# Two-layer gated feed-forward and attention trunk with split-precision matmuls

A Trainium2 kernel in Tile, and a series of changes to it. Each change is traced through the code, then its result is given.

The kernel carries a 256 by 1024 residual in `xr` through four gated feed-forward phases and two mixers, and multiplies by the streamed weights in F32R high and low halves with three matmuls per product. `Stream` loads weight tiles by DMA into three raw slots and splits them on ScalarE and VectorE into four `whi`/`wlo` slots, in the order in which the phases take them. In `ffn` the `turn` closures and `keep` fill the 22 blocks of `hTh` and `hTl`, and `project` accumulates the down projection in PSUM banks. Row pairs named in `MIXED` use seven block products in place of eight, with the sums held in `wxh`, `wxl` and the parts from `mix_rows`. Tile orders accesses through dependencies and slot releases; `begin` runs under `tc.manual_schedule()`.

## The inputs

The reference program's inputs, by name, type and shape:

~~~text
x: float32 [1, 256, 1024]
ffn1_norm: float32 [2, 1024]
ffn1_w_gate: float32 [2, 1024, 2816]
ffn1_w_up: float32 [2, 1024, 2816]
ffn1_w_down: float32 [2, 2816, 1024]
mix_norm: float32 [2, 1024]
ffn2_norm: float32 [2, 1024]
ffn2_w_gate: float32 [2, 1024, 2816]
ffn2_w_up: float32 [2, 1024, 2816]
ffn2_w_down: float32 [2, 2816, 1024]
ab_w_in: float32 [1, 1024, 2560]
ab_v_norm: float32 [1, 4, 128]
ab_w_spatial: float32 [1, 4, 128, 128]
ab_b_spatial: float32 [1, 4, 128]
ab_w_out: float32 [1, 1024, 1024]
c_w_in: float32 [1, 1024, 3072]
c_w_out: float32 [1, 1024, 1024]
final_norm: float32 [1024]
~~~

## The kernel

This version passes the check below.

~~~python
import math
from contextlib import ExitStack
import numpy as np
import concourse.bass as bass
import concourse.tile as tile
from concourse import mybir
from concourse._compat import with_exitstack
F32 = mybir.dt.float32
F32R = mybir.dt.float32r
AF = mybir.ActivationFunctionType
ALU = mybir.AluOpType
S = 256
D = 1024
NT = S // 128
KD = D // 128
FF = 2816
FT = FF // 128
EPS = 1e-6
HD = 64
SCALE = HD ** -0.5
CH = 2048
PATTERNS = ((128, 1), (512, 4), (2048, 16))
RAW, SPL = 3, 4
PAIRS = 3
HEAT = 9
DOWN = [6, 8, 0, 10, 12, 2, 14, 16, 18, 4, 20]
MIXED = (6, 8, 10, 12, 14, 16, 18)
LINE, SHIFT = 64, 16
EDGE, GAP = 56, 8
class Stream:
    def __init__(self, nc, pools):
        self.nc, (self.raw_pool, self.hi_pool, self.lo_pool) = nc, pools
        self.specs, self.raws, self.parts = [], {}, {}
        self.loaded = self.split = self.done = self.next = self.mixes = 0
        self.held = False
    def add(self, src, nk, w, shift=0, pieces=2, mixed=False):
        self.specs.append((src if isinstance(src, tuple) else (src,), nk, w, 4 if len(self.specs) < 2 else 2 if len(self.specs) < 6 else 1, shift,
                           0 if mixed else pieces))
    def load_one(self):
        for _ in self.load_parts():
            pass
    def load_parts(self):
        j = self.loaded
        src, nk, w, cuts, _, _ = self.specs[j]
        raw = self.raw_pool.tile([128, CH], F32, name="raw")
        to = raw[:, : nk * w].rearrange("p (k c) -> p k c", k=nk)
        n = nk // cuts
        c = w // len(src)
        for j, part in enumerate(src):
            part = part.rearrange("(k p) c -> p k c", p=128)
            for i in range(0, nk, n):
                self.nc.sync.dma_start(to[:, i : i + n, j * c : (j + 1) * c], part[:, i : i + n])
                yield
        self.raws[self.loaded] = raw
        self.loaded += 1
    def split_one(self):
        for _ in self.split_parts():
            pass
    def split_parts(self):
        j = self.split
        nc = self.nc
        _, nk, w, _, shift, pieces = self.specs[j]
        n = nk * w
        raw = self.raws.pop(j)
        hi, lo = (p.tile([128, CH + LINE], F32R, name=m)[:, shift : shift + n]
                  for p, m in ((self.hi_pool, "whi"), (self.lo_pool, "wlo")))
        self.parts[j] = tuple(t.rearrange("p (k c) -> p k c", k=nk) for t in (hi, lo))
        if not pieces:
            self.split_mixed(j, raw, hi, lo)
        else:
            h = n // pieces
            for a in range(0, n, h):
                self.split_piece(hi[:, a : a + h], lo[:, a : a + h], raw[:, a : a + h])
                yield
        self.split += 1
    def split_piece(self, hi, lo, raw):
        self.nc.scalar.activation(hi, raw, AF.Copy)
        self.nc.vector.tensor_sub(lo, raw, hi.bitcast(F32))
    def split_mixed(self, j, raw, hi, lo):
        nc = self.nc
        lead = self.homes == 1 and self.mixes % 2 == 0
        self.mixes += 1
        b11, b12, b21, _ = (raw[:, i * 512 : (i + 1) * 512] for i in range(4))
        wx = self.mix_pool.tile([128, 3, 512], F32, name="wx")
        wxh, wxl = (self.mix_pool.tile([128, 3, 512], F32R, name=m, bufs=self.homes) for m in ("wxh", "wxl"))
        nc.vector.tensor_sub(wx[:, :2, :], raw.rearrange("p (a b c) -> p a b c", a=2, b=2)[:, :, 1, :],
                             raw[:, :1024].rearrange("p (a c) -> p a c", a=2))
        if not lead:
            self.split_piece(hi[:, 1024:], lo[:, 1024:], raw[:, 1024:])
        nc.vector.tensor_add(b12, wx[:, 1, :], b11)
        nc.vector.tensor_sub(wx[:, 2, :], b21, b12)
        if lead:
            self.split_piece(wxh, wxl, wx)
            self.split_piece(hi[:, 1024:], lo[:, 1024:], raw[:, 1024:])
        self.split_piece(hi[:, :1024], lo[:, :1024], raw[:, :1024])
        if not lead:
            self.split_piece(wxh, wxl, wx)
        self.parts[j] += (wxh, wxl)
    def pump(self):
        n = len(self.specs)
        while True:
            if self.loaded < n and self.loaded - RAW < self.split:
                self.load_one()
            elif not self.held and self.split < self.loaded and self.split - SPL < self.done:
                self.split_one()
            else:
                break
    def hold(self):
        self.held = True
    def go_on(self):
        self.held = False
        self.pump()
    def take(self):
        self.pump()
        j = self.next
        self.next += 1
        return self.parts[j]
    def take_split(self):
        j = self.next
        self.next += 1
        return self.parts[j]
    def free_split(self):
        self.parts.pop(self.done)
        self.done += 1
    def free(self, n=1):
        for _ in range(n):
            self.parts.pop(self.done)
            self.done += 1
        self.pump()
@with_exitstack
def trunk(ctx: ExitStack, tc: tile.TileContext, a, out):
    nc = tc.nc
    x = a["x"][0]
    cp = ctx.enter_context(tc.tile_pool(name="cp", bufs=1))
    wk = ctx.enter_context(tc.tile_pool(name="wk", bufs=2))
    xp = ctx.enter_context(tc.tile_pool(name="xp", bufs=1))
    raw_pool = ctx.enter_context(tc.tile_pool(name="rawp", bufs=RAW, side="right"))
    ctx.enter_context(tc.tile_pool(name="edge", bufs=1, side="right")).tile([128, EDGE], F32, name="edge")
    hi_pool = ctx.enter_context(tc.tile_pool(name="hip", bufs=SPL, side="right"))
    lo_pool = ctx.enter_context(tc.tile_pool(name="lop", bufs=SPL, side="right"))
    ps = ctx.enter_context(tc.tile_pool(name="ps", bufs=8, space=bass.MemoryType.PSUM))
    def bank():
        return ps.tile([128, 512], F32, name="bank")
    st = Stream(nc, (raw_pool, hi_pool, lo_pool))
    def add_cols(m, c0, w, pieces=2):
        n = CH // w
        for k in range(0, KD, n):
            st.add(m[k * 128 : (k + n) * 128, c0 : c0 + w], n, w, SHIFT if w == 256 else 0,
                   pieces if len(st.specs) > 1 else 4)
    def add_ffn(wg, wu, wd):
        first = 256 if st.specs else 512
        if first == 512:
            for m in (wg, wu):
                add_cols(m, 0, 512)
        else:
            for k in range(0, KD, 4):
                st.add(tuple(m[k * 128 : (k + 4) * 128, :256] for m in (wg, wu)), 4, 512)
        for c in range(first, FF, 256):
            for m in (wg, wu):
                add_cols(m, c, 256)
        add_rows(wd, DOWN, MIXED)
    def add_rows(m, order, mixed=()):
        for k in order:
            st.add(m[k * 128 : (k + 2) * 128, :], 2, D, mixed=k in mixed)
    add_ffn(a["ffn1_w_gate"][0], a["ffn1_w_up"][0], a["ffn1_w_down"][0])
    wab = a["ab_w_in"][0]
    add_cols(wab, 1024, 512)
    add_cols(wab, 2048, 512)
    add_cols(wab, 1536, 256)
    add_cols(wab, 1792, 256)
    for c in range(2):
        add_cols(wab, c * 256, 256)
        add_cols(wab, 512 + c * 256, 256)
    add_rows(a["ab_w_out"][0], (4, 6, 0, 2))
    add_ffn(a["ffn2_w_gate"][0], a["ffn2_w_up"][0], a["ffn2_w_down"][0])
    add_ffn(a["ffn1_w_gate"][1], a["ffn1_w_up"][1], a["ffn1_w_down"][1])
    wc = a["c_w_in"][0]
    add_cols(wc, 2048, 512, 4)
    for c in range(4):
        add_cols(wc, c * 256, 256, 2 if c else 4)
        add_cols(wc, 1024 + c * 256, 256, 2 if c else 4)
    add_cols(wc, 2560, 512)
    add_rows(a["c_w_out"][0], (0, 2, 4, 6), (0, 2))
    add_ffn(a["ffn2_w_gate"][1], a["ffn2_w_up"][1], a["ffn2_w_down"][1])
    def rows(v, n):
        return bass.AP(tensor=v.tensor, offset=v.offset, ap=[[0, 128], [1, n]])
    gT = cp.tile([128, 6 * KD], F32, name="gT")
    xr = [cp.tile([128, D], F32, name=f"x{t}") for t in range(NT)]
    half_neg = cp.tile([128, 8], F32, name="half_neg")
    ident = cp.tile([128, 128], F32, name="ident")
    nc.gpsimd.memset(ident, 1.0)
    nc.gpsimd.affine_select(ident, ident, pattern=[[1, 128]], compare_op=ALU.is_equal, fill=0.0,
                            base=0, channel_multiplier=-1)
    nc.gpsimd.memset(half_neg, -0.5)
    warm = wk.tile([128, 128], F32, name="warm", bufs=1)
    nc.vector.memset(warm, 0.0)
    ones = cp.tile([128, 128], F32, name="ones")
    nc.gpsimd.memset(ones, 1.0)
    gain_of = [(0, 0), (1, 0), (2, 0), (0, 1), (1, 1), (2, 1)]
    def mm3(p, sh, sl, mh, ml, start, stop):
        nc.tensor.matmul(p, sh, mh, start=start, stop=False)
        nc.tensor.matmul(p, sh, ml, start=False, stop=False)
        nc.tensor.matmul(p, sl, mh, start=False, stop=stop)
    def split(hi, lo, src):
        nc.scalar.activation(hi, src, AF.Copy)
        nc.vector.tensor_sub(lo, src, hi.bitcast(F32))
    xT = {}
    def rsqrt(y, m, n):
        nc.gpsimd.tensor_tensor(y, m, half_neg[:, :n], op=ALU.pow)
    pend, rstd = {}, {}
    fg = {}
    def last_gain(sl):
        h = sl.start // 512
        return fg[h][:, sl.start - h * 512 : sl.stop - h * 512]
    class Norm:
        def __init__(self, t, nxt):
            self.t, self.nxt = t, nxt
            self.ss = wk.tile([128, 2], F32, name="ss")
            self.xn = wk.tile([128, D], F32, name="xn")
            pend[t] = self
        def add(self, h, bank, factor):
            sl = slice(h * 512, (h + 1) * 512)
            xs = xr[self.t][:, sl]
            if factor == 1.0:
                return nc.vector.tensor_add(xs, bank, xs)
            else:
                return nc.vector.scalar_tensor_tensor(xs, bank, factor, xs, op0=ALU.mult, op1=ALU.add)
        def square(self, h, engine=nc.scalar):
            sl = slice(h * 512, (h + 1) * 512)
            if engine is nc.vector:
                xs = xr[self.t][:, sl]
                nc.vector.tensor_tensor_reduce(self.xn[:, sl], xs, xs, 1.0 / D, 0.0, op0=ALU.mult, op1=ALU.add,
                                               accum_out=self.ss[:, h : h + 1])
                return
            return nc.scalar.activation(self.xn[:, sl], xr[self.t][:, sl], AF.Square, scale=1.0 / math.sqrt(D),
                                 accum_out=self.ss[:, h : h + 1])
        def root(self):
            m = wk.tile([128, 1], F32, name="ms")
            mean = nc.vector.tensor_scalar(m, self.ss[:, 0:1], self.ss[:, 1:2], EPS, op0=ALU.add, op1=ALU.add)
            y = wk.tile([128, 1], F32, name="rstd", bufs=4)
            rsqrt(y, m, 1)
            rstd[self.t] = y
            return mean
        def last_add(self, q, sl, bank, factor):
            xs = xr[self.t][:, sl]
            nc.vector.scalar_tensor_tensor(xs, bank, factor, xs, op0=ALU.mult, op1=ALU.add)
            if q == 1:
                sl = slice(512, 768)
                xs = xr[self.t][:, sl]
            if q < 2:
                nc.scalar.activation(self.xn[:, sl], xs, AF.Square, scale=1.0 / math.sqrt(D),
                                     accum_out=self.ss[:, q : q + 1])
            else:
                m = wk.tile([128, 1], F32, name="ms")
                nc.vector.tensor_tensor_reduce(self.xn[:, sl], xs, xs, 1.0 / D, self.m, op0=ALU.mult, op1=ALU.add,
                                               accum_out=m)
                rstd[self.t] = wk.tile([128, 1], F32, name="rstd", bufs=4)
                rsqrt(rstd[self.t], m, 1)
            nc.vector.tensor_mul(self.xg[:, sl], xs, last_gain(sl))
            if q == 1:
                self.m = wk.tile([128, 1], F32, name="ms")
                nc.vector.tensor_scalar(self.m, self.ss[:, 0:1], self.ss[:, 1:2], EPS, op0=ALU.add, op1=ALU.add)
        def stats(self):
            self.square(0)
            self.square(1)
            return self.root()
        def scale(self, engines=(nc.scalar, nc.scalar)):
            y = rstd[self.t]
            for h, e in enumerate(engines):
                sl = slice(h * 512, (h + 1) * 512)
                if e is nc.scalar:
                    e.activation(self.xn[:, sl], xr[self.t][:, sl], AF.Copy, scale=y)
                else:
                    e.tensor_scalar(self.xn[:, sl], xr[self.t][:, sl], y, None, op0=ALU.mult)
        def turn(self, engines=(nc.scalar, nc.scalar)):
            self.scale(engines)
            if self.t == 0:
                new_xT()
            self.turn_half(0)
            self.turn_half(1)
        def turn_half(self, h):
            for _ in self.turn_parts(h):
                pass
        def turn_parts(self, h, pairs=False):
            t = self.t
            n, layer = gain_of[self.nxt]
            p = [bank(), bank()]
            for k in range(4):
                c = (h * 4 + k) * 128
                nc.tensor.transpose(p[k // 2][:, k % 2 * 128 : (k % 2 + 1) * 128], self.xn[:, c : c + 128], ident)
            for ks in ((0, 1), (2, 3)) if pairs else ((0,), (1,), (2,), (3,)):
                yield
                args = []
                for k in ks:
                    i, j = divmod(k, 2)
                    kk = h * 4 + k
                    g = gT[:, (n * 2 + layer) * KD + kk : (n * 2 + layer) * KD + kk + 1]
                    args.append((p[i][:, j * 128 : (j + 1) * 128], xT["h"][:, kk, t, :], xT["l"][:, kk, t, :], g))
                for pk, hi, lo, g in args:
                    high = nc.scalar.activation(hi, pk, AF.Copy, scale=g)
                for pk, hi, lo, g in args:
                    low = nc.vector.scalar_tensor_tensor(lo, pk, g, hi.bitcast(F32), op0=ALU.mult, op1=ALU.subtract)
                self.turned = high, low
        def gained(self, h, engine):
            sl = slice(h * 512, (h + 1) * 512)
            engine.tensor_mul(self.xg[:, sl], xr[self.t][:, sl], last_gain(sl))
        def final(self, cut=512):
            y = rstd[self.t]
            for h, sl in enumerate((slice(0, cut), slice(cut, D))):
                if h == 0:
                    nc.scalar.activation(self.xn[:, sl], self.xg[:, sl], AF.Copy, scale=y)
                else:
                    nc.vector.tensor_scalar(self.xn[:, sl], self.xg[:, sl], y, None, op0=ALU.mult)
                (nc.scalar, nc.sync)[h].dma_start(out[0, self.t * 128 : (self.t + 1) * 128, sl], self.xn[:, sl])
    xp.tile([128, GAP], F32, name="gap")
    def new_xT():
        xT["h"] = xp.tile([128, KD, NT, 128], F32R, name="xTh")
        xT["l"] = xp.tile([128, KD, NT, 128], F32R, name="xTl")
    def rowwise(p, t, k0, w, ks):
        for k in ks:
            xh, xl = xT["h"][:, k0 + k, t, :], xT["l"][:, k0 + k, t, :]
            nc.tensor.matmul(p, xh, w[0][:, k, :], start=k0 + k == 0, stop=False)
            nc.tensor.matmul(p, xh, w[1][:, k, :], start=False, stop=False)
            nc.tensor.matmul(p, xl, w[0][:, k, :], start=False, stop=k0 + k == KD - 1)
    def colwise(p, w, c, x=None):
        for k in range(KD):
            cs = slice(c * 128, (c + 1) * 128)
            h, l = w[0][:, k, cs], w[1][:, k, cs]
            xh, xl = [v[:, k] for v in (x or (xT["h"], xT["l"]))]
            nc.tensor.matmul(p, h, xh, start=k == 0, stop=False)
            nc.tensor.matmul(p, h, xl, start=False, stop=False)
            nc.tensor.matmul(p, l, xh, start=False, stop=k == KD - 1)
    def behind(scalar, vector, *steps):
        with tc.issue_after(scalar.ins), tc.issue_after(vector.ins):
            for f in steps:
                f()
    def project(tiles, order, nfinal, factor, nxt, after=None, mixed={}, inside=None):
        th, tl = tiles
        banks = {}
        begun, late = set(), []
        def started(t, h):
            first = (t, h) not in begun
            begun.add((t, h))
            return first
        def mixed_part(k, w):
            i = list(mixed).index(k)
            e = [[v[:, j, :] for v in mixed[k]] for j in range(3)]
            a = [[[v[:, k + j, t, :] for v in tiles] for t in range(NT)] for j in range(2)]
            b = [[[v[:, j, h * 512 : (h + 1) * 512] for v in w[:2]] for h in range(2)] for j in range(2)]
            x = [[v[:, j, :] for v in w[2:]] for j in range(3)]
            own = [((0, 0), a[1][0], b[1][0]), ((0, 1), e[2], b[1][1]), (1, a[0][0], b[0][0]), (6, e[1], b[0][1])]
            sums = [(5, e[0], x[0]), (7, a[0][1], x[1]), ((1, 0), a[1][1], x[2])]
            for n, (key, s, m) in enumerate(own + sums if st.homes == 1 and i % 2 else sums + own):
                single = type(key) is int
                if key not in banks:
                    banks[key] = bank()
                first = i == 0 if single else started(*key)
                mm3(banks[key], *s, *m, first, single and i == len(mixed) - 1)
                if inside:
                    inside((i, n))
            if i < len(mixed) - 1:
                return
            p1, p5, p6, p7 = (banks[j] for j in (1, 5, 6, 7))
            x = [[xr[t][:, h * 512 : (h + 1) * 512] for h in range(2)] for t in range(NT)]
            u = st.mix_pool.tile([128, 3, 512], F32, name="wx")
            def onto(xs, v):
                nc.vector.scalar_tensor_tensor(xs, v, factor, xs, op0=ALU.mult, op1=ALU.add)
            onto(x[0][0], p1)
            nc.scalar.copy(u[:, 0, :], p1)
            nc.vector.tensor_add(u[:, 0, :], p6, u[:, 0, :])
            nc.vector.tensor_add(u[:, 1, :], p5, u[:, 0, :])
            onto(x[0][1], u[:, 1, :])
            def second_rows():
                nc.vector.tensor_add(u[:, 2, :], p7, u[:, 0, :])
                onto(x[1][0], u[:, 2, :])
                nc.vector.tensor_add(u[:, 1, :], p5, u[:, 2, :])
                onto(x[1][1], u[:, 1, :])
            late.append(second_rows)
        def part(t, k, w, kw, hs):
            for h in hs:
                if (t, h) not in banks:
                    banks[t, h] = bank()
            sh, sl = th[:, k, t, :], tl[:, k, t, :]
            last = k == order[-1]
            for h in hs:
                first = started(t, h)
                cs = slice(h * 512, (h + 1) * 512)
                nc.tensor.matmul(banks[t, h], sh, w[0][:, kw, cs], start=first, stop=False)
                nc.tensor.matmul(banks[t, h], sh, w[1][:, kw, cs], start=False, stop=False)
            for h in hs:
                cs = slice(h * 512, (h + 1) * 512)
                nc.tensor.matmul(banks[t, h], sl, w[0][:, kw, cs], start=False, stop=last)
        head = order[: len(order) - nfinal]
        w = None
        for i, k in enumerate(head):
            if i % 2 == 0:
                w = st.take()
            if k in mixed:
                mixed_part(k, w)
            elif k - 1 not in mixed:
                for t in range(NT):
                    part(t, k, w, i % 2, (0, 1))
            if i % 2 == 1:
                st.free()
            if after:
                after(i)
        tail = order[len(order) - nfinal :]
        ws = [st.take() for _ in range(nfinal // 2)]
        last = nxt == 6
        n0, n1 = Norm(0, nxt), Norm(1, nxt)
        if last:
            n0.xg, n1.xg = (st.mix_pool.tile([128, 3, 512], F32R, name=m, bufs=st.homes).rearrange("p j c -> p (j c)")[:, :D].bitcast(F32)
                            for m in ("wxh", "wxl"))
        for h, i in [(h, 2 * c + i) for c in range(2) for h in range(2) for i in range(2)] if after else \
                [(h, i) for h in range(2) for i in range(4)]:
            k = tail[i]
            part(0, k, ws[i // 2], k % 2, (h,))
            if after and h == 0:
                after(len(head) + i)
            if i < 3:
                continue
            n0.add(h, banks[0, h], factor)
            if h == 0 and nxt in (2, 5):
                nc.scalar.activation(wk.tile([128, 1], F32, name="ms"), xr[0][:, :1], AF.Silu)
            if last:
                n0.gained(h, nc.vector)
        if last:
            for f in late:
                f()
        mean = n0.stats()
        with tc.issue_after(mean.ins):
            for f in () if last else late:
                f()
        if last:
            n0.final()
            rest = bank()
            for q, (c0, c1) in enumerate(((0, 512), (512, 768), (768, D))):
                b = rest[:, :256] if q == 2 else banks[1, q]
                for i, k in enumerate(tail):
                    w = [u[:, i % 2, c0:c1] for u in ws[i // 2]]
                    mm3(b[:, : c1 - c0], th[:, k, 1, :], tl[:, k, 1, :], *w, q == 2 and i == 0, k == order[-1])
                n1.last_add(q, slice(c0, D if q else c1), b, factor)
            n1.final(384)
            return
        for c, w in enumerate(ws):
            for h in range(2):
                for i in range(2):
                    part(1, tail[2 * c + i], w, tail[2 * c + i] % 2, (h,))
                    if c == 1 and h == 0 and i == 1:
                        n0.scale()
                        new_xT()
                        n0.turn_half(0)
                    if c == 1 and h == 1 and i == 0:
                        n0.turn_half(1)
                if c == 1:
                    add = n1.add(h, banks[1, h], factor)
                    square = n1.square(h)
        n1.root()
        if nxt == 1:
            behind(square, add, lambda: st.free(2))
    def mix_rows(pool, k, hm, e):
        a11, a21, a12, a22 = (hm[:, i * 128 : (i + 1) * 128] for i in range(4))
        e = e[:, :384].rearrange("p (j c) -> p j c", j=3)
        nc.vector.tensor_add(e[:, 0, :], a21, a22)
        nc.vector.tensor_sub(a21, a11, a21)
        nc.vector.tensor_sub(e[:, 1, :], e[:, 0, :], a11)
        nc.vector.tensor_sub(e[:, 2, :], a12, e[:, 1, :])
        if pool is wk:
            both = wk.tile([128, D], F32, name="xn").bitcast(F32R)
            parts = [both[:, c : c + 384].rearrange("p (j c) -> p j c", j=3) for c in (0, 384)]
        else:
            parts = [pool.tile([128, 3, 128], F32R, name=f"{n}{k}") for n in ("seh", "sel")]
        split(*parts, e)
        return parts
    def heat(n):
        for _ in range(n):
            nc.tensor.matmul(bank()[:, :128], warm, warm, start=True, stop=True)
    def begin(bp, fp, pb):
        xgx = bp.tile([128, KD, S + 8], F32, name="xf")
        xgh, xgl = (bp.tile([128, KD, S], F32R, name=m) for m in ("xgh", "xgl"))
        xf = xgx[:, :, :S]
        def fetch(k, n, engine):
            engine.dma_start(xgx[:, k : k + n, :], a["xt"][:, k : k + n, :])
        fetch(0, 1, nc.sync)
        first = st.load_parts()
        next(first)
        nc.scalar.activation(wk.tile([128, 1], F32, name="ms"), half_neg[:, :1], AF.Copy)
        nc.scalar.dma_start(gT, a["gt"])
        fetch(1, 1, nc.sync)
        next(first)
        fetch(2, 2, nc.sync)
        for _ in first:
            pass
        fetch(4, 2, nc.sync)
        second = st.load_parts()
        next(second)
        next(second)
        fetch(6, 2, nc.sync)
        for _ in second:
            pass
        st.load_one()
        def products(m, w, k0, k):
            for t in range(NT):
                nc.tensor.matmul(pb[t, m], xgh[:, k0 + k, t * 128 : (t + 1) * 128], w[0][:, k, :],
                                 start=k0 + k == 0, stop=False)
            for t in range(NT):
                nc.tensor.matmul(pb[t, m], xgl[:, k0 + k, t * 128 : (t + 1) * 128], w[0][:, k, :],
                                 start=False, stop=False)
            for t in range(NT):
                nc.tensor.matmul(pb[t, m], xgh[:, k0 + k, t * 128 : (t + 1) * 128], w[1][:, k, :],
                                 start=False, stop=k0 + k == KD - 1)
        def part(k):
            g = xgx[:, k, S : S + 1]
            nc.scalar.activation(xgh[:, k, :], xf[:, k, :], AF.Copy, scale=g)
            nc.vector.scalar_tensor_tensor(xgl[:, k, :], xf[:, k, :], g, xgh[:, k, :].bitcast(F32),
                                           op0=ALU.mult, op1=ALU.subtract)
        heat(HEAT)
        for m in range(2):
            for t in range(NT):
                pb[t, m] = bank()
        for i in range(2):
            parts = st.split_parts()
            for k in range(4):
                part(4 * i + k)
                next(parts)
            for _ in parts:
                pass
            st.load_one()
            if i == 0:
                for t in range(NT):
                    nc.sync.dma_start(xr[t], x[t * 128 : (t + 1) * 128, :])
            w = st.take_split()
            for k in range(4):
                products(0, w, 4 * i, k)
            st.free_split()
        for i in range(2):
            st.split_one()
            w = st.take_split()
            for k in range(4):
                products(1, w, 4 * i, k)
            st.free_split()
            st.load_one()
        for t in range(NT):
            pend[t].square(0)
            pend[t].square(1, nc.vector)
            pend[t].root()
        xg = [v.rearrange("p k (t c) -> p k t c", t=NT) for v in (xgh, xgl)]
        rb = bank()
        for t in range(NT):
            dg = bp.tile([128, 128], F32, name="dg", bufs=2)
            nc.vector.tensor_scalar(dg, ident, rstd[t], None, op0=ALU.mult)
            nc.tensor.matmul(rb[:, t * 128 : (t + 1) * 128], ones, dg, start=True, stop=True)
        rs = bp.tile([128, 2, S], F32, name="rs")
        new_xT()
        def normed():
            for k in range(0, KD + 2, 2):
                for i in range(k, min(k + 2, KD)):
                    nc.vector.scalar_tensor_tensor(xf[:, i, :], xf[:, i, :], gT[:, i : i + 1], rs[:, 0, :],
                                                   op0=ALU.mult, op1=ALU.mult)
                if k:
                    xk = xf[:, k - 2 : k, :].rearrange("p k (t c) -> p k t c", t=NT)
                    split(xT["h"][:, k - 2 : k], xT["l"][:, k - 2 : k], xk)
        pair = []
        for _ in range(2):
            st.split_one()
            st.load_one()
        for j in range(2):
            nc.scalar.copy(rs[:, j, :], rb[:, :S])
        normed()
        st.split_one()
        st.load_one()
        for m in range(2):
            w = st.take_split()
            p = bank()
            for j in range(2):
                colwise(p[:, j * S : (j + 1) * S], w, j, xg)
            st.free_split()
            pair.append(p)
        rs = rs.rearrange("p j c -> p (j c)")
        g = bp.tile([128, 512], F32, name="g")
        nc.vector.tensor_mul(g, pair[0], rs)
        sil = fp.tile([128, 512], F32, name="sil", bufs=2)
        nc.scalar.activation(sil, g, AF.Silu)
        nc.vector.tensor_mul(g, sil, pair[1])
        hm = bp.tile([128, 512], F32, name="gh")
        nc.vector.tensor_mul(hm, g, rs)
        return hm
    def ffn(phase, begin=None):
        with ExitStack() as pools:
            fp = pools.enter_context(tc.tile_pool(name="fp", bufs=1))
            hT = [fp.tile([128, FT, NT, 128], F32R, name=n) for n in ("hTh", "hTl")]
            todo = []
            late = 4 if begin else 2
            def gated(pg, pu, r=None):
                n = pg.shape[-1]
                g = fp.tile([128, 512], F32, name="sil", bufs=2)[:, :n]
                hm = fp.tile([128, 512], F32, name="hm", bufs=2)[:, :n]
                if r is None:
                    nc.scalar.activation(g, pg, AF.Silu)
                    nc.vector.tensor_mul(hm, g, pu)
                else:
                    nc.scalar.activation(g, pg, AF.Silu, scale=r)
                    nc.vector.scalar_tensor_tensor(hm, pu, r, g, op0=ALU.mult, op1=ALU.mult)
                return hm
            def finish(t, r=None):
                hm = gated(pb[t, 0], pb[t, 1], r)
                def turn():
                    p = bank()
                    for j in range(late):
                        nc.tensor.transpose(p[:, j * 128 : (j + 1) * 128], hm[:, j * 128 : (j + 1) * 128], ident)
                    split(hT[0][:, :late, t, :], hT[1][:, :late, t, :],
                          p[:, : late * 128].rearrange("p (k c) -> p k c", k=late))
                todo.append(turn)
            def turn_all():
                for f in todo:
                    f()
                todo.clear()
            ws, pb = {}, {}
            def block(t, mid=None):
                p = bank()
                pb[t, 0], pb[t, 1] = p[:, :256], p[:, 256:]
                for i in range(2):
                    if t == 0:
                        ws[i] = st.take()
                    if i and mid:
                        rowwise(p, t, 4, ws[i], range(3))
                        mid()
                    rowwise(p, t, i * 4, ws[i], range(3, 4) if i and mid else range(4))
                    if t == 1:
                        st.free()
            def keep(k, hm):
                split(hT[0][:, k : k + 2], hT[1][:, k : k + 2], hm.rearrange("p (k t c) -> p k t c", k=2, t=NT))
            if begin:
                with tc.tile_pool(name="bp", bufs=1) as bp, tc.manual_schedule():
                    hm = begin(bp, fp, pb)
                    for t in range(NT):
                        finish(t, rstd[t])
                    keep(4, hm)
            else:
                block(0, lambda: pend[1].turn((nc.vector, nc.scalar)))
                behind(*pend[1].turned, lambda: finish(0), lambda: st.free(2))
                block(1)
                finish(1)
            st.mixes, st.homes = 0, 2
            mq = st.mix_pool = pools.enter_context(tc.tile_pool(name="mq", bufs=1))
            mixed = {}
            for k in range(6 if begin else 2, FT, 2):
                ps2 = []
                for _ in range(2):
                    p = bank()
                    w = st.take()
                    for j in range(2):
                        colwise(p[:, j * S : (j + 1) * S], w, j)
                    st.free()
                    ps2.append(p)
                    turn_all()
                hm = gated(*ps2)
                if k in MIXED:
                    mixed[k] = mix_rows(wk if k in MIXED[:2] else mq, k, hm, fp.tile([128, 512], F32, name="sil", bufs=2))
                keep(k, hm)
            if phase == 5:
                for h in range(2):
                    fg[h] = fp.tile([128, 512], F32, name="sil", bufs=2)
                    nc.scalar.dma_start(fg[h], rows(a["final_norm"][h * 512 : (h + 1) * 512], 512))
            project(hT, [k + j for k in DOWN for j in range(2)], 4, 0.5, phase + 1, mixed=mixed)
    def make_attention(mp, mask_cols, nheads, v, mix, engine, mixed={}, seven=()):
        qs, ks, scs, probs, pts = {}, {}, {}, {}, {}
        mask = mp.tile([128, 384], F32, name="mask")
        nc.scalar.dma_start(mask, a["consts"][:, mask_cols])
        def put_q(p, bk):
            qq = mp.tile([128, S + LINE], F32, name="q", bufs=PAIRS)
            qs[p] = qq[:, SHIFT : SHIFT + S]
            nc.scalar.copy(qs[p], bk[:, :S])
        def put_k(p, bk):
            ks[p] = mp.tile([128, S], F32, name="k", bufs=PAIRS)
            nc.vector.tensor_copy(ks[p], bk[:, :S])
        def scores(h):
            p, j = divmod(h, 2)
            for g in (p, p + 1) if h % 4 == 0 else ():
                q, k = qs.pop(g), ks.pop(g)
                scs[g] = bank(), bank()
                for b, (c0, n) in enumerate(((0, 128), (128, 256))):
                    for i in range(2):
                        r = slice(i * 64, i * 64 + 64)
                        nc.tensor.matmul(scs[g][i][:, c0 : c0 + n], q[r, b * 128 : b * 128 + 128], k[r, :n],
                                         start=True, stop=True)
            sc = scs[p][j]
            pr = mp.tile([128, 384], F32, name="pr", bufs=4)
            nm = wk.tile([128, 2], F32, name="nm")
            l = wk.tile([128, 2], F32, name="l")
            for b, (c0, n) in enumerate(((0, 128), (128, 256))):
                cs = slice(c0, c0 + n)
                nc.vector.tensor_tensor_reduce(pr[:, cs], sc[:, cs], mask[:, cs], -SCALE, 3e38,
                                               op0=ALU.add, op1=ALU.min, accum_out=nm[:, b : b + 1])
                nc.scalar.activation(pr[:, cs], pr[:, cs], AF.Exp, bias=nm[:, b : b + 1], scale=-1.0,
                                     accum_out=l[:, b : b + 1])
            rl = wk.tile([128, 2], F32, name="rl")
            nc.vector.reciprocal(rl, l)
            for b, (c0, n) in enumerate(((0, 128), (128, 256))):
                cs = slice(c0, c0 + n)
                e = nc.vector if h in (13, 15) else engine
                if e is nc.scalar:
                    nc.scalar.activation(pr[:, cs], pr[:, cs], AF.Copy, scale=rl[:, b : b + 1])
                else:
                    e.tensor_scalar(pr[:, cs], pr[:, cs], rl[:, b : b + 1], None, op0=ALU.mult)
            probs[h] = pr
        def turn(h):
            p, j = divmod(h, 2)
            pr = probs.pop(h)
            tp = bank()
            for i in range(3):
                nc.tensor.transpose(tp[:, i * 128 : (i + 1) * 128], pr[:, i * 128 : (i + 1) * 128], ident)
            if j == 0:
                pts[p] = mp.tile([128, 2, 384], F32, name="pt", bufs=3)
            nc.scalar.copy(pts[p][:, j, :], tp[:, :384])
        def weighted(p, o):
            pt = pts.pop(p)
            for t, (c0, n) in enumerate(((0, 256), (256, 128))):
                for j in range(2):
                    r = slice(j * 64, j * 64 + 64)
                    vs = slice(p * 128 + j * 64, p * 128 + j * 64 + 64)
                    last = nc.tensor.matmul(o[r, S - n : S], v[:, t, vs], pt[:, j, c0 : c0 + n],
                                            start=t == 0, stop=t == 1)
            return last
        def weighted_two(p):
            o = bank()
            with tc.issue_after(weighted(p + 1, o[:, S:]).ins):
                weighted(p, o[:, :S])
            if p in seven:
                hm = mp.tile([128, 512], F32, name="hm", bufs=2)
                nc.scalar.copy(hm, o)
                mixed[p] = mix_rows(st.mix_pool, p, hm, mp.tile([128, 512], F32, name="e"))
                split(mix[0][:, p : p + 2], mix[1][:, p : p + 2], hm.rearrange("p (k t c) -> p k t c", k=2, t=NT))
                return
            for q in (p + 1, p):
                split(mix[0][:, q], mix[1][:, q], o[:, (q - p) * S : (q - p + 1) * S].rearrange("p (t c) -> p t c", t=NT))
        return put_q, put_k, scores, turn, weighted_two
    def mix_tiles(mp):
        return [mp.tile([128, KD, NT, 128], F32R, name=n) for n in ("mixh", "mixl")]
    def v_tile(mp, n):
        return mp.tile([128, NT, n], F32, name="vt")
    def run_events(ev, s):
        for f in ev.pop(s, []):
            f()
    def ab_mixer(phase):
        with tc.tile_pool(name="mp", bufs=1) as mp:
            mix = mix_tiles(mp)
            v = v_tile(mp, 512)
            vn = mp.tile([128, NT, 512], F32, name="vn")
            uT = mp.tile([128, 4, S], F32, name="uT")
            put_q, put_k, scores, turn, weighted = make_attention(mp, slice(0, 384), 8, v, mix, nc.scalar)
            vgain = mp.tile([128, 512], F32, name="vgain")
            nc.scalar.dma_start(vgain, rows(a["ab_v_norm"][0], 512))
            wsp = mp.tile([128, 4, 128], F32, name="wsp")
            nc.scalar.dma_start(wsp, a["ab_w_spatial"][0].rearrange("g p q -> p g q"))
            sbias = mp.tile([128, 512], F32, name="sbias")
            nc.scalar.dma_start(sbias, rows(a["ab_b_spatial"][0], 512))
            wsT = mp.tile([128, 4, 128], F32, name="wsT")
            def turn_spatial():
                pw = bank()
                for g in range(4):
                    nc.tensor.transpose(pw[:, g * 128 : (g + 1) * 128], wsp[:, g, :], ident)
                nc.vector.tensor_copy(wsT, pw.rearrange("p (g c) -> p g c", g=4))
                nc.gpsimd.affine_select(wsT, wsT, pattern=[[0, 4], [1, 128]], compare_op=ALU.is_ge, fill=0.0,
                                        base=0, channel_multiplier=-1)
            ws, pb = {}, {}
            def block(t, m, mid=None):
                pb[t, m] = bank()
                for i in range(2):
                    if i == 1 and mid:
                        mid()
                    if t == 0:
                        ws[m, i] = st.take()
                    rowwise(pb[t, m], t, i * 4, ws[m, i], range(4))
                    if t == 1:
                        st.free()
            def keep_v(t):
                nc.vector.tensor_copy(v[:, t, :], pb[t, 0])
            def keep_g(t):
                g = mp.tile([128, 512], F32, name="gv")
                nc.scalar.activation(g, pb[t, 1], AF.Gelu_apprx_tanh)
                ss = wk.tile([128, 4], F32, name="ssg")
                for q in range(4):
                    nc.scalar.activation(vn[:, t, q * 128 : (q + 1) * 128], g[:, q * 128 : (q + 1) * 128], AF.Square,
                                         accum_out=ss[:, q : q + 1])
                m = wk.tile([128, 4], F32, name="msg")
                nc.vector.tensor_scalar(m, ss, 1.0 / 128, EPS, op0=ALU.mult, op1=ALU.add)
                y = wk.tile([128, 4], F32, name="rsg")
                rsqrt(y, m, 4)
                for q in range(4):
                    cs = slice(q * 128, (q + 1) * 128)
                    nc.vector.scalar_tensor_tensor(vn[:, t, cs], g[:, cs], y[:, q : q + 1], vgain[:, cs],
                                                   op0=ALU.mult, op1=ALU.mult)
            block(0, 0)
            block(0, 1, pend[1].turn)
            keep_v(0)
            keep_g(0)
            block(1, 0)
            block(1, 1)
            keep_v(1)
            keep_g(1)
            def mixing(g):
                p = bank()
                for t in range(NT):
                    nc.tensor.matmul(p[:, t * 128 : (t + 1) * 128], vn[:, t, g * 128 : (g + 1) * 128],
                                     wsT[:, g, :], start=True, stop=True)
                tmp = mp.tile([128, NT, 128], F32, name="tmp", bufs=2)
                pv = p[:, :S].rearrange("p (t c) -> p t c", t=NT)
                for t in range(NT):
                    nc.vector.tensor_add(tmp[:, t, :], pv[:, t, :], sbias[:, g * 128 : (g + 1) * 128])
                nc.vector.tensor_mul(tmp, tmp, uT[:, g, :].rearrange("p (t c) -> p t c", t=NT))
                split(mix[0][:, 4 + g], mix[1][:, 4 + g], tmp)
            ev = {}
            def at(s, f, *args):
                ev.setdefault(s, []).append(lambda: f(*args))
            turn_spatial()
            for i, s in enumerate((2, 4, 5, 6)):
                at(s, mixing, i)
            for h, s in enumerate((10, 11, 11, 12, 14, 14, 15, 15)):
                at(s, turn, h)
            for h, s in enumerate((8, 8, 8, 8, 12, 12, 12, 12)):
                at(s, scores, h)
            for p, s in ((0, 13), (2, 16)):
                at(s, weighted, p)
            slot = 0
            for c in range(2):
                w = st.take()
                for j in range(2):
                    p = bank()
                    colwise(p[:, :S], w, j)
                    nc.scalar.activation(uT[:, 2 * c + j, :], p[:, :S], AF.Gelu_apprx_tanh)
                    run_events(ev, slot)
                    slot += 1
                st.free()
            for c in range(2):
                for put in (put_q, put_k):
                    w = st.take()
                    for j in range(2):
                        p = bank()
                        colwise(p[:, :S], w, j)
                        put(2 * c + j, p)
                        run_events(ev, slot)
                        slot += 1
                    st.free()
            project(mix, [4, 5, 6, 7, 0, 1, 3, 2], 4, 1.0, phase + 1, lambda i: run_events(ev, 12 + i))
            assert not ev
    def c_mixer(phase):
        with tc.tile_pool(name="mp", bufs=1) as mp, tc.tile_pool(name="mq", bufs=1) as mq:
            st.mix_pool, st.mixes, st.homes = mq, 0, 1
            mixed = {}
            mix = mix_tiles(mp)
            v = v_tile(mp, D)
            put_q, put_k, scores, turn, weighted = make_attention(mp, slice(384, 768), 16, v, mix, nc.gpsimd,
                                                                  mixed, (0, 2))
            ws, pb = {}, {}
            def block(t, m, mid=None, turned=None):
                pb[t, m] = bank()
                for i in range(2):
                    if t == 0:
                        ws[m, i] = st.take()
                    if i and turned:
                        rowwise(pb[t, m], t, 4, ws[m, i], range(3))
                        turned()
                    rowwise(pb[t, m], t, i * 4, ws[m, i], range(3, 4) if i and turned else range(4))
                    if t == 1:
                        st.free()
                    if mid:
                        mid()
                cs = slice(m * 512, (m + 1) * 512)
                nc.vector.tensor_copy(v[:, t, cs], pb[t, m])
            ev = {}
            slot = 0
            def at(s, f, *args):
                ev.setdefault(s, []).append(lambda: f(*args))
            def step():
                nonlocal slot
                run_events(ev, slot)
                slot += 1
            for h, s in enumerate((6, 7, 7, 8, 10, 11, 11, 12, 14, 15, 15, 16, 18, 19, 19, (0, 0))):
                at(s, turn, h)
            for h, s in enumerate((4, 4, 4, 4, 8, 8, 8, 8, 12, 12, 12, 12, 16, 16, 16, 16)):
                at(s, scores, h)
            for p, s in ((0, 10), (2, 14), (4, (0, 3)), (6, (1, 1))):
                at(s, weighted, p)
            for s, f in ((14, st.hold), (18, st.go_on), ((0, 5), st.hold), (24, st.go_on)):
                at(s, f)
            block(0, 0, turned=lambda: pend[1].turn((nc.vector, nc.scalar)))
            behind(*pend[1].turned, lambda: st.free(2))
            block(1, 0)
            for c in range(4):
                for put in (put_q, put_k):
                    w = st.take()
                    for j in range(2):
                        p = bank()
                        colwise(p[:, :S], w, j)
                        put(2 * c + j, p)
                        step()
                    st.free()
            block(0, 1, step)
            block(1, 1, step)
            project(mix, [0, 1, 2, 3, 4, 5, 7, 6], 4, 1.0, phase + 1, lambda i: step(), mixed, lambda s: run_events(ev, s))
            assert not ev, ev.keys()
    Norm(0, 0)
    Norm(1, 0)
    ffn(0, begin)
    ab_mixer(1)
    ffn(2)
    ffn(3)
    c_mixer(4)
    ffn(5)
def _constants():
    q = np.arange(256)[:, None]
    k = np.arange(256)[None, :]
    dist = q - k
    count = np.zeros((256, 256), np.float64)
    for window, dilation in PATTERNS:
        count += (dist >= 0) & (dist % dilation == 0) & (dist <= window)
    with np.errstate(divide="ignore"):
        ma = np.where(count > 0, np.log(np.maximum(count, 1)) / SCALE, -1e30)
    mc = np.where(dist >= 0, 0.0, -1e30)
    def fold(m):
        return np.concatenate([m[:128, :128], m[128:, :]], axis=1)
    return np.concatenate([fold(ma), fold(mc)], axis=1).astype(np.float32)
_INS = ['x', 'ffn1_w_gate', 'ffn1_w_up', 'ffn1_w_down', 'ffn2_w_gate', 'ffn2_w_up', 'ffn2_w_down',
        'ab_w_in', 'ab_v_norm', 'ab_w_spatial', 'ab_b_spatial', 'ab_w_out',
        'c_w_in', 'c_w_out', 'final_norm']
def kernel(**inputs):
    import concourse.bacc as bacc
    from concourse.bass_utils import run_bass_kernel_spmd
    nc = bacc.Bacc("TRN2", target_bir_lowering=False, num_devices=1, dynamic_dma_scratch_size=1024)
    arrays, args = {}, {}
    x = np.asarray(inputs["x"])[0]
    made = {
        "consts": _constants(),
        "xt": np.ascontiguousarray(np.concatenate(
            [x.T, np.repeat(np.asarray(inputs["ffn1_norm"])[0][:, None], 8, axis=1)],
            axis=1).reshape(KD, 128, S + 8).transpose(1, 0, 2)),
        "gt": np.ascontiguousarray(np.concatenate(
            [np.asarray(inputs[n]).reshape(2 * KD, 128) for n in ("ffn1_norm", "mix_norm", "ffn2_norm")]).T),
    }
    for name in _INS + list(made):
        v = made[name] if name in made else np.ascontiguousarray(inputs[name])
        arrays[f"in_{name}"] = v
        args[name] = nc.dram_tensor(f"in_{name}", v.shape, mybir.dt.from_np(v.dtype), kind="ExternalInput").ap()
    out = nc.dram_tensor("out", (1, S, D), F32, kind="ExternalOutput").ap()
    with tile.TileContext(nc) as tc:
        trunk(tc, args, out)
    r = run_bass_kernel_spmd(nc, [arrays], core_ids=[0])
    return r.results[0]["out"]
~~~

## The check

Each version is built for the chip and then run in the instruction-level simulator with its race detector on. The run must end, and the outputs must be finite and agree with the reference within bounds. A version can fail by a data race (a PSUM bank conflict among them), a semaphore race, a deadlock, NaN or inf, wrong values, a read of memory that it has not written, or a refusal by the build. The simulator fills memory that was never written with NaN and refuses most reads of bytes that still belong to an earlier tile. Tile gives a tile its slot at its first write; tiles of one tag take their slots in the order in which the code first writes them, while other ready work may be reordered; a deadlock over slots is found when the kernel is built.

## Change 1, to the kernel above

~~~diff
--- before.py
+++ after.py
@@ -23,8 +23,8 @@
 RAW, SPL = 3, 4
 PAIRS = 3
 HEAT = 9
-DOWN = [6, 8, 0, 10, 12, 2, 14, 16, 18, 4, 20]
-MIXED = (6, 8, 10, 12, 14, 16, 18)
+DOWN = [4, 6, 8, 0, 10, 12, 2, 14, 16, 18, 20]
+MIXED = (6, 8, 10, 12, 14, 16)
 LINE, SHIFT = 64, 16
 EDGE, GAP = 56, 8
 class Stream:
@@ -78,11 +78,11 @@
         self.nc.vector.tensor_sub(lo, raw, hi.bitcast(F32))
     def split_mixed(self, j, raw, hi, lo):
         nc = self.nc
-        lead = self.homes == 1 and self.mixes % 2 == 0
+        lead = self.mixes % 2 == 0
         self.mixes += 1
         b11, b12, b21, _ = (raw[:, i * 512 : (i + 1) * 512] for i in range(4))
         wx = self.mix_pool.tile([128, 3, 512], F32, name="wx")
-        wxh, wxl = (self.mix_pool.tile([128, 3, 512], F32R, name=m, bufs=self.homes) for m in ("wxh", "wxl"))
+        wxh, wxl = (self.mix_pool.tile([128, 3, 512], F32R, name=m) for m in ("wxh", "wxl"))
         nc.vector.tensor_sub(wx[:, :2, :], raw.rearrange("p (a b c) -> p a b c", a=2, b=2)[:, :, 1, :],
                              raw[:, :1024].rearrange("p (a c) -> p a c", a=2))
         if not lead:
@@ -409,7 +409,7 @@
         last = nxt == 6
         n0, n1 = Norm(0, nxt), Norm(1, nxt)
         if last:
-            n0.xg, n1.xg = (st.mix_pool.tile([128, 3, 512], F32R, name=m, bufs=st.homes).rearrange("p j c -> p (j c)")[:, :D].bitcast(F32)
+            n0.xg, n1.xg = (st.mix_pool.tile([128, 3, 512], F32R, name=m).rearrange("p j c -> p (j c)")[:, :D].bitcast(F32)
                             for m in ("wxh", "wxl"))
         for h, i in [(h, 2 * c + i) for c in range(2) for h in range(2) for i in range(2)] if after else \
                 [(h, i) for h in range(2) for i in range(4)]:
~~~

The change reorders `DOWN`, drops 18 from `MIXED`, applies the alternating `lead` order to the feed-forward phases, and gives `wxh` and `wxl` one slot each. Two things are to be checked: whether each wait for the single `wxh` or `wxl` slot ends without needing work queued behind it, and whether every bank in `project` still gets exactly one starting matmul.

`split_mixed` writes `wxh` and `wxl`, and apart from the `tensor_sub` in `split_piece` only the nine `sums` matmuls of that pair's `mixed_part` read them; they run first there, since `st.homes` stays 2 in `ffn`. Tiles are split and consumed in one order. Pair 8 is split after the gate tile of k = 20 is freed, and its `wxh` waits for the `sums` of pair 6. Those need pair 6's own `wxh`, its `mix_rows` parts and six banks. With the two of k = 20 that makes eight of eight, and `gated` of k = 18 already precedes. Each later wait points back in the same way, at matmuls on tiles split earlier. `n0.xg` and `n1.xg` ask for the same default count and wait only for pair 16.

`order` begins 4, 5, so `part` opens (0,0), (0,1), (1,0) and (1,1), and `started` is true once for each. In `mixed_part` banks 1, 5, 6 and 7 start at `i == 0`, pair 6, while the tuple keys are already in `begun`. Eight banks get eight starts.

Verdict: it passes the check.

Result: the version passed the check.

## Change 2, on top of change 1

~~~diff
--- before.py
+++ after.py
@@ -209,9 +209,6 @@
         nc.gpsimd.tensor_tensor(y, m, half_neg[:, :n], op=ALU.pow)
     pend, rstd = {}, {}
     fg = {}
-    def last_gain(sl):
-        h = sl.start // 512
-        return fg[h][:, sl.start - h * 512 : sl.stop - h * 512]
     class Norm:
         def __init__(self, t, nxt):
             self.t, self.nxt = t, nxt
@@ -256,7 +253,7 @@
                                                accum_out=m)
                 rstd[self.t] = wk.tile([128, 1], F32, name="rstd", bufs=4)
                 rsqrt(rstd[self.t], m, 1)
-            nc.vector.tensor_mul(self.xg[:, sl], xs, last_gain(sl))
+            nc.vector.tensor_mul(self.xg[:, sl], xs, fg[0][:, sl])
             if q == 1:
                 self.m = wk.tile([128, 1], F32, name="ms")
                 nc.vector.tensor_scalar(self.m, self.ss[:, 0:1], self.ss[:, 1:2], EPS, op0=ALU.add, op1=ALU.add)
@@ -303,7 +300,7 @@
                 self.turned = high, low
         def gained(self, h, engine):
             sl = slice(h * 512, (h + 1) * 512)
-            engine.tensor_mul(self.xg[:, sl], xr[self.t][:, sl], last_gain(sl))
+            engine.tensor_mul(self.xg[:, sl], xr[self.t][:, sl], fg[0][:, sl])
         def final(self, cut=512):
             y = rstd[self.t]
             for h, sl in enumerate((slice(0, cut), slice(cut, D))):
@@ -350,7 +347,7 @@
             x = [[v[:, j, :] for v in w[2:]] for j in range(3)]
             own = [((0, 0), a[1][0], b[1][0]), ((0, 1), e[2], b[1][1]), (1, a[0][0], b[0][0]), (6, e[1], b[0][1])]
             sums = [(5, e[0], x[0]), (7, a[0][1], x[1]), ((1, 0), a[1][1], x[2])]
-            for n, (key, s, m) in enumerate(own + sums if st.homes == 1 and i % 2 else sums + own):
+            for n, (key, s, m) in enumerate(sums + own if i % 2 == 0 else own + sums):
                 single = type(key) is int
                 if key not in banks:
                     banks[key] = bank()
@@ -582,19 +579,22 @@
         sil = fp.tile([128, 512], F32, name="sil", bufs=2)
         nc.scalar.activation(sil, g, AF.Silu)
         nc.vector.tensor_mul(g, sil, pair[1])
-        hm = bp.tile([128, 512], F32, name="gh")
+        hm = fp.tile([128, 512], F32, name="hm", bufs=2)
         nc.vector.tensor_mul(hm, g, rs)
         return hm
     def ffn(phase, begin=None):
         with ExitStack() as pools:
             fp = pools.enter_context(tc.tile_pool(name="fp", bufs=1))
             hT = [fp.tile([128, FT, NT, 128], F32R, name=n) for n in ("hTh", "hTl")]
+            if phase == 5:
+                fg[0] = fp.tile([128, D], F32, name="fg0")
+                nc.scalar.dma_start(fg[0], rows(a["final_norm"], D))
             todo = []
             late = 4 if begin else 2
-            def gated(pg, pu, r=None):
+            def gated(pg, pu, r=None, name="hm"):
                 n = pg.shape[-1]
                 g = fp.tile([128, 512], F32, name="sil", bufs=2)[:, :n]
-                hm = fp.tile([128, 512], F32, name="hm", bufs=2)[:, :n]
+                hm = fp.tile([128, 512], F32, name=name, bufs=2)[:, :n]
                 if r is None:
                     nc.scalar.activation(g, pg, AF.Silu)
                     nc.vector.tensor_mul(hm, g, pu)
@@ -603,7 +603,7 @@
                     nc.vector.scalar_tensor_tensor(hm, pu, r, g, op0=ALU.mult, op1=ALU.mult)
                 return hm
             def finish(t, r=None):
-                hm = gated(pb[t, 0], pb[t, 1], r)
+                hm = gated(pb[t, 0], pb[t, 1], r, "hmt")
                 def turn():
                     p = bank()
                     for j in range(late):
@@ -641,7 +641,6 @@
                 behind(*pend[1].turned, lambda: finish(0), lambda: st.free(2))
                 block(1)
                 finish(1)
-            st.mixes, st.homes = 0, 2
             mq = st.mix_pool = pools.enter_context(tc.tile_pool(name="mq", bufs=1))
             mixed = {}
             for k in range(6 if begin else 2, FT, 2):
@@ -653,15 +652,13 @@
                         colwise(p[:, j * S : (j + 1) * S], w, j)
                     st.free()
                     ps2.append(p)
-                    turn_all()
+                    if not begin:
+                        turn_all()
                 hm = gated(*ps2)
                 if k in MIXED:
-                    mixed[k] = mix_rows(wk if k in MIXED[:2] else mq, k, hm, fp.tile([128, 512], F32, name="sil", bufs=2))
+                    mixed[k] = mix_rows(mq, k, hm, fp.tile([128, 512], F32, name="sil", bufs=2))
                 keep(k, hm)
-            if phase == 5:
-                for h in range(2):
-                    fg[h] = fp.tile([128, 512], F32, name="sil", bufs=2)
-                    nc.scalar.dma_start(fg[h], rows(a["final_norm"][h * 512 : (h + 1) * 512], 512))
+            turn_all()
             project(hT, [k + j for k in DOWN for j in range(2)], 4, 0.5, phase + 1, mixed=mixed)
     def make_attention(mp, mask_cols, nheads, v, mix, engine, mixed={}, seven=()):
         qs, ks, scs, probs, pts = {}, {}, {}, {}, {}
@@ -846,7 +843,7 @@
             assert not ev
     def c_mixer(phase):
         with tc.tile_pool(name="mp", bufs=1) as mp, tc.tile_pool(name="mq", bufs=1) as mq:
-            st.mix_pool, st.mixes, st.homes = mq, 0, 1
+            st.mix_pool = mq
             mixed = {}
             mix = mix_tiles(mp)
             v = v_tile(mp, D)
~~~

The change loads the final gain once into `fg0`, renames and moves some temporaries, alternates product order in every phase, and moves the first phase's `turn_all` after its loop. Two things are to be checked: whether the `hmt` and `hm` slots outlast the deferred turns without blocking the loop, and whether `hTh` and `hTl` blocks 0 to 3 are written before `project` reads them.

`finish` runs twice per phase and names its tile `hmt` with `bufs=2`, so two tiles take two slots, and the loop never asks for that tag. In the first phase both stay held until the transposes of the deferred `turn` calls. The loop's `gated` uses `hm`, also two slots: one goes to the tile `begin` returns, which `keep(4, hm)` reads before the loop. Each later `hm` is read by `keep` and, for a pair in `MIXED`, by `mix_rows` of its own iteration, so the next request waits only on work traced ahead of it.

With `begin`, `late` is 4, and the `turn_all()` after the loop runs both closures; each writes `[:, :late, t, :]` of both halves, t = 0 and 1. `keep` covers blocks 4 to 21. The call stands before `project`, whose matmuls on blocks 0 to 3 therefore depend on those writes. In the first phase the two banks of k = 20, the two of the turns and the six up to pair 6's `sums` make ten, while pair 8's `wxh`, traced ahead of `gated` of k = 20, waits for those `sums`. That `gated` frees two banks without needing `hmt` or `wxh`, and as ready work it may go ahead of the waiting write. Other phases turn blocks 0 and 1 inside the loop, where k starts at 2.

Verdict: it passes the check.

Result: the version passed the check.

## Change 3, to the kernel above

~~~diff
--- before.py
+++ after.py
@@ -653,7 +653,8 @@
                         colwise(p[:, j * S : (j + 1) * S], w, j)
                     st.free()
                     ps2.append(p)
-                    turn_all()
+                    if not begin:
+                        turn_all()
                 hm = gated(*ps2)
                 if k in MIXED:
                     mixed[k] = mix_rows(wk if k in MIXED[:2] else mq, k, hm, fp.tile([128, 512], F32, name="sil", bufs=2))
~~~

The change makes the `turn_all()` call inside the column loop of `ffn` conditional on `begin` being absent. Two things are to be checked: whether blocks 0 to 3 of `hTh` and `hTl` are written before `project` reads them in the phase that has `begin`, and whether the two `hm` slots taken by `finish` become free for `gated` in the loop.

In the first phase `begin` is given and `late` is 4. `finish` computes `hm` for t = 0 and 1 and only appends `turn` to `todo`; `turn` holds the sole writes of `hT[0][:, :late, t, :]` and `hT[1][:, :late, t, :]`. `keep(4, hm)` writes blocks 4 and 5, and the loop from k = 6 writes 6 to 21. The call inside the loop is the only `turn_all()` in `ffn`, and `if not begin:` now skips it on all eight trips, twice each. Both closures stay in `todo` when `project` starts.

The two `hm` slots do not stall. With `turn` never traced, the last access of each tile is the `scalar_tensor_tensor` in `gated`, so both slots come free for the loop.

`project` follows `DOWN`: pairs 6 and 8 go through `mixed_part` on written blocks, then `part(0, 0, ...)` passes `th[:, 0, t, :]` as the stationary operand. That is block 0 of `hTh`, which nothing has written. The matmul reads uninitialised SBUF; on a chip it would multiply stale bytes into the residual.

Verdict: it reads memory that it has not written, or goes out of bounds.

Result: the version read memory that it had not written, or went out of bounds.

~~~text
RuntimeError: Attempt to read data for sbuf tensor hTh_100 (id: 17) accessed memory that's uninitialized
~~~

## Change 4, to the kernel above

~~~diff
--- before.py
+++ after.py
@@ -409,7 +409,7 @@
         last = nxt == 6
         n0, n1 = Norm(0, nxt), Norm(1, nxt)
         if last:
-            n0.xg, n1.xg = (st.mix_pool.tile([128, 3, 512], F32R, name=m, bufs=st.homes).rearrange("p j c -> p (j c)")[:, :D].bitcast(F32)
+            n0.xg, n1.xg = (st.mix_pool.tile([128, 3, 512], F32R, name=m).rearrange("p j c -> p (j c)")[:, :D].bitcast(F32)
                             for m in ("wxh", "wxl"))
         for h, i in [(h, 2 * c + i) for c in range(2) for h in range(2) for i in range(2)] if after else \
                 [(h, i) for h in range(2) for i in range(4)]:
~~~

The change removes `bufs=st.homes` from the `wxh` and `wxl` tiles that back `n0.xg` and `n1.xg`, leaving the pool's default count. Two things are to be checked: whether the tags `wxh` and `wxl` may be requested with this count after `split_mixed` used `st.homes`, and whether each `xg` gets a slot whose earlier readers have finished before `gained` writes it.

In `ffn` the pool is `tc.tile_pool(name="mq", bufs=1)` and `st.homes` is set to 2 just above it. `split_mixed` asks for `wxh` and `wxl` with `bufs=self.homes`, which is 2. In phase 5 `MIXED` gives seven such requests, and all seven lie in the head of `order`, so all are traced before the tail. Then `nxt == 6` makes `last` true, and the changed line asks the same pool for the same two names with no count, which means the pool's 1. A name is the tag, and all tiles of a tag share one set of slots, so one tag would have to own two slots and one slot. The build refuses this at the first `tile` call of the generator, for `wxh`.

The slots themselves would be free in time: `n0.xg` and `n1.xg` sit on different tags, and the last readers of both are matmuls of the head, traced ahead of `gained`. That point is never reached. Phases 0, 2 and 3 do not take the branch, so the refusal comes in `ffn(5)`.

Verdict: the build refuses it.

Result: the version was refused by the build.

~~~text
AssertionError: In a pool, same tags must have the same bufs, align_bytes and offset, but bufs 1 != 2 or align_bytes 32 != 32 or offset None != None for wxh
  line 910, in trunk: ffn(5)
  line 665, in ffn: project(hT, [k + j for k in DOWN for j in range(2)], 4, 0.5, phase + 1, mixed=mixed)
  line 412, in project: n0.xg, n1.xg = (st.mix_pool.tile([128, 3, 512], F32R, name=m).rearrange("p j c -> p (j c)")[:, :D].bitcast(F32)
  line 412, in <genexpr>: n0.xg, n1.xg = (st.mix_pool.tile([128, 3, 512], F32R, name=m).rearrange("p j c -> p (j c)")[:, :D].bitcast(F32)
~~~

## Change 5, on top of change 2

~~~diff
--- before.py
+++ after.py
@@ -462,11 +462,7 @@
         nc.vector.tensor_sub(a21, a11, a21)
         nc.vector.tensor_sub(e[:, 1, :], e[:, 0, :], a11)
         nc.vector.tensor_sub(e[:, 2, :], a12, e[:, 1, :])
-        if pool is wk:
-            both = wk.tile([128, D], F32, name="xn").bitcast(F32R)
-            parts = [both[:, c : c + 384].rearrange("p (j c) -> p j c", j=3) for c in (0, 384)]
-        else:
-            parts = [pool.tile([128, 3, 128], F32R, name=f"{n}{k}") for n in ("seh", "sel")]
+        parts = [pool.tile([128, 3, 128], F32R, name=f"{n}{k}") for n in ("seh", "sel")]
         split(*parts, e)
         return parts
     def heat(n):
@@ -574,7 +570,7 @@
             st.free_split()
             pair.append(p)
         rs = rs.rearrange("p j c -> p (j c)")
-        g = bp.tile([128, 512], F32, name="g")
+        g = fp.tile([128, 512], F32, name="hm", bufs=2)
         nc.vector.tensor_mul(g, pair[0], rs)
         sil = fp.tile([128, 512], F32, name="sil", bufs=2)
         nc.scalar.activation(sil, g, AF.Silu)
~~~

The change removes the `wk` branch of `mix_rows` and takes the temporary `g` in `begin` from the `hm` tag of `fp` instead of from `bp`. Two things are to be checked: whether the two `hm` slots hold `g` and the returned `hm` until their last reads, and whether every caller of `mix_rows` passes a pool with room for its `seh` and `sel` tiles.

`begin` takes `g` as the first `hm` tile and the returned `hm` as the second, with `bufs=2`. `g` is written from `pair[0]`, read by the Silu, written again from `sil` and `pair[1]`, and last read by `nc.vector.tensor_mul(hm, g, rs)`. In the manual order both `finish` calls come next, but they draw on `hmt`, so no third `hm` is asked for before `keep(4, hm)` makes the last read of the second tile. In the loop `gated` at k = 6 and k = 8 waits only for reads traced ahead of it.

`mix_rows` has two callers: `ffn` passes `mq` and `weighted_two` passes `st.mix_pool`, so `pool is wk` was never true. In `ffn` six pairs of parts take 12 × 1,536 = 18,432 bytes, and `wx`, `wxh`, `wxl` take 18,432 more. With 61,440 in `fp` in phase 5 and 127,584 in the lasting pools, the sum is 225,888 bytes, below the 229,376 that the Trainium skill's page on SBUF gives a partition, with room for the 1,024 of DMA scratch.

Verdict: it passes the check.

Result: the version passed the check.

## Change 6, to the kernel above

~~~diff
--- before.py
+++ after.py
@@ -23,8 +23,8 @@
 RAW, SPL = 3, 4
 PAIRS = 3
 HEAT = 9
-DOWN = [6, 8, 0, 10, 12, 2, 14, 16, 18, 4, 20]
-MIXED = (6, 8, 10, 12, 14, 16, 18)
+DOWN = [4, 6, 8, 0, 10, 12, 2, 14, 16, 18, 20]
+MIXED = (6, 8, 10, 12, 14, 16)
 LINE, SHIFT = 64, 16
 EDGE, GAP = 56, 8
 class Stream:
~~~

The change moves 4 to the front of `DOWN` and drops 18 from `MIXED`, so 18 joins 20 in the tail as an ordinary pair. Two things are to be checked: whether the banks that `part` now opens before the first `mixed_part` each get one starting matmul, and whether the `xn` slots used by `mix_rows` are released before `Norm` writes its own.

`order` now begins 4, 5, so the first products go through `part`. At k = 4 it opens (0,0), (0,1), (1,0) and (1,1), and `started` returns true once for each. Pair 6 follows with `i == 0`: banks 5, 7, 1 and 6 start there, and the tuple keys are found in `begun`, so their `mm3` gets a false `start`. The Trainium skill's page on PSUM says that a starting matmul clears the written-bits of its whole bank in the quadrants that it writes, all four here; each of the eight banks, equal to the pool's eight slots, is cleared once. Pair 18 is plain on both sides: `add_rows` and the loop both test `MIXED`, so neither its weights nor its `hm` are recombined. With two `wxh` slots pair 10 waits for the `sums` of pair 6, whose tile is split ahead of it.

`mix_rows` takes `wk` for `MIXED[:2]`, still 6 and 8, which fills both `xn` slots. Their last readers are the matmuls of the first two `mixed_part` calls, in the head. `n0` first writes its `xn` in `n0.stats()` and `n1` in `n1.square(h)`, or in `n1.last_add` where `last` is true, all after the head, so each waits on earlier matmuls that need neither tile.

Verdict: it passes the check.

Result: the version passed the check.
